# A change to a kernel

A Trainium2 kernel in Tile for eight cores. Each change is traced through the code before it is run; then its result is given, and at the end why.

## The inputs

From the reference program:

~~~python
D_MODEL = 1024
BATCH = 1
SEQ = 256
DEPTH = 2
DEC_BATCH = 1
DEC_SEQ = 256
PAST_LEN = 128
BRANCH_WIDTH = 512
N_BRANCHES = 5
DIFF_HEADS = 4
DIFF_HEAD_DIM = 64
DIFF_V_DIM = 128
PARTIAL_ROPE_DIM = DIFF_HEAD_DIM // 4
ROPE_THETA = 500000.0
SC_KERNEL = 3
CONF_KERNEL = 31
MLA_HEADS = 4
MLA_NOPE = 64
MLA_ROPE = 32
MLA_V = 128
MLA_Q_RANK = 256
MLA_KV_RANK = 128
MLA_ROPE_THETA = 10000.0
MEM_HEADS = 4
MEM_HEAD_DIM = 128
N_MEM = 256
Q_BLOCK = 128
EPS = 1e-6
IN_SPLITS = (
    DIFF_HEADS * 2 * DIFF_HEAD_DIM, DIFF_HEADS * 2 * DIFF_HEAD_DIM, DIFF_HEADS * DIFF_V_DIM, BRANCH_WIDTH,
    BRANCH_WIDTH, BRANCH_WIDTH, BRANCH_WIDTH, BRANCH_WIDTH,
    2 * BRANCH_WIDTH, BRANCH_WIDTH,
    MLA_Q_RANK, MLA_KV_RANK, MLA_ROPE, BRANCH_WIDTH,
    MEM_HEADS * MEM_HEAD_DIM, BRANCH_WIDTH,
    N_BRANCHES * D_MODEL,
)
IN_COLS = sum(IN_SPLITS)
kernel_name = "hybrid_parallel_gated_encoder"
_drawn_inputs = setup_float32
def setup_float32(seed: int = 0) -> dict:
    key = jax.random.key(0)
    ks = jax.random.split(key, 32)
    f32 = jnp.float32
    n = lambda k, shape, s=1.0: (jax.random.normal(k, shape, f32) * s)
    gain = lambda k, shape: 1.0 + 0.02 * jax.random.normal(k, shape, f32)
    return {
        "x_prompt": n(ks[0], (BATCH, SEQ, D_MODEL)),
        "x_sample": n(ks[1], (DEC_BATCH, DEC_SEQ, D_MODEL)),
        "mem_prompt": n(ks[2], (BATCH, N_MEM, D_MODEL)),
        "mem_sample": n(ks[3], (DEC_BATCH, N_MEM, D_MODEL)),
        "norm_pre": gain(ks[4], (DEPTH, D_MODEL)),
        "w_in": n(ks[5], (DEPTH, D_MODEL, IN_COLS), D_MODEL ** -0.5),
        "diff_lambda": n(ks[6], (DEPTH, 4, DIFF_HEAD_DIM), 0.1),
        "diff_subln": gain(ks[7], (DEPTH, DIFF_V_DIM)),
        "sconv_w": n(ks[8], (DEPTH, SC_KERNEL, BRANCH_WIDTH), SC_KERNEL ** -0.5),
        "conf_dw_w": n(ks[9], (DEPTH, CONF_KERNEL, BRANCH_WIDTH), CONF_KERNEL ** -0.5),
        "conf_dw_b": n(ks[10], (DEPTH, BRANCH_WIDTH), 0.02),
        "conf_ln_g": gain(ks[11], (DEPTH, BRANCH_WIDTH)),
        "conf_ln_b": n(ks[12], (DEPTH, BRANCH_WIDTH), 0.02),
        "mla_q_norm": gain(ks[13], (DEPTH, MLA_Q_RANK)),
        "mla_w_uq": n(ks[14], (DEPTH, MLA_Q_RANK, MLA_HEADS * (MLA_NOPE + MLA_ROPE)), MLA_Q_RANK ** -0.5),
        "mla_kv_norm": gain(ks[15], (DEPTH, MLA_KV_RANK)),
        "mla_w_ukv": n(ks[16], (DEPTH, MLA_KV_RANK, MLA_HEADS * (MLA_NOPE + MLA_V)), MLA_KV_RANK ** -0.5),
        "mem_norm": gain(ks[17], (DEPTH, D_MODEL)),
        "mem_w_kv": n(ks[18], (DEPTH, D_MODEL, 2 * MEM_HEADS * MEM_HEAD_DIM), D_MODEL ** -0.5),
        "w_branch": n(ks[19], (DEPTH, N_BRANCHES, BRANCH_WIDTH, D_MODEL), BRANCH_WIDTH ** -0.5),
        "w_out": n(ks[20], (DEPTH, D_MODEL, D_MODEL), D_MODEL ** -0.5),
        "norm_post": gain(ks[21], (DEPTH, D_MODEL)),
    }
def setup_float32(seed=0):
    import zlib
    import numpy as np
    out = dict(_drawn_inputs(seed))
    spreads = {}
    factors = {'diff_subln': 11.534,
     'conf_dw_b': 2.847,
     'conf_ln_g': 14.619,
     'conf_ln_b': 30.85,
     'mla_q_norm': 8.0,
     'mla_kv_norm': 8.0,
     'mem_norm': 8.0}
    for name, (base, spread) in spreads.items():
        noise = np.random.default_rng([zlib.crc32(name.encode()), seed]).standard_normal(out[name].shape)
        drawn = base * np.exp(spread * noise) if base else spread * noise
        out[name] = __import__('jax').numpy.asarray(drawn.astype(out[name].dtype))
    for name, factor in factors.items():
        out[name] = (out[name] * factor).astype(out[name].dtype)
    return out
def setup_inputs():
    return {k: jnp.asarray(v).astype(jnp.bfloat16) for k, v in setup_float32(0).items()}
~~~

## The kernel

This version passes the check below. Parts that the changes do not touch are left out, as marked.

~~~python
import math
from contextlib import ExitStack
import numpy as np
import concourse.bass as bass
from concourse import mybir
from concourse.kernels.custom_comms.operand import DstId, remote_transfer
from concourse.kernels.custom_comms.subchip_allgather import plan
from concourse.libnrt import PhysicalAddress, get_dma_mask_from_physical, logical_to_physical_core_id
BF = mybir.dt.bfloat16
HF = mybir.dt.float16
F32 = mybir.dt.float32
AF = mybir.ActivationFunctionType
ALU = mybir.AluOpType
AX = mybir.AxisListType
P = 128
T = 256
D = 1024
# ... lines 18 to 23 left out
def _rope_consts():
# ... lines 25 to 45 left out
    gsum = (np.arange(P)[:, None] % 32 == np.arange(P)[None, :] % 32).astype(np.float32) / D
# ... lines 47 to 50 left out
        kernel = _Kernel(tc, ins, outs, es)
        with tc.manual_schedule():
            kernel.run()
class _Kernel:
    DOUBLE = ("ga", "gb", "bc", "bx")
    def __init__(self, tc, ins, outs, es):
# ... lines 57 to 61 left out
        self.cst = es.enter_context(tc.sbuf_pool(name="cst", bufs=1))
        self.w1 = es.enter_context(tc.sbuf_pool(name="w1", bufs=1))
        self.wk = es.enter_context(tc.sbuf_pool(name="wk", bufs=2))
# ... lines 65 to 71 left out
        self.S = [dict(), dict()]
        self.flight = []
    def load_x(self, pre):
        x = self.cst.tile([P, 2, 2, T], BF, name=f"own_{pre}")
        for t in range(2):
            for j, n in enumerate(("prompt", "sample")):
                src = self.ins[f"{pre}_{n}"][0].rearrange("(t r i) c -> t r i c", t=2, r=4)[t][bass.ds(self.q, 1)]
                self.nc.sync.dma_start(out=x[:, j, t, :], in_=src.rearrange("o i (g c) -> (o g) i c", g=4))
        return x
    def mine(self, x):
        return x[:, bass.ds(self.st, 1), :, :].rearrange("p a t c -> p (a t) c")
    def load_gain(self):
        self.rows = self.cst.tile([64, 2, P], BF, name="rows")
# ... lines 85 to 93 left out
    def small_loads(self):
        ins, cst = self.ins, self.cst
        qs = bass.ds(self.q * P, P)
        one = lambda ap: ap.rearrange("l (o c) -> o l c", o=1)
        self.rowz = cst.tile([4, 2, P], BF, name="rowz")
        self.gp = cst.tile([P, 2, T], BF, name="gp")
        self.dl = cst.tile([P, 2, 4 * 64], BF, name="dl")
# ... lines 101 to 109 left out
    def hold(self, ap):
        n = self.nheld = getattr(self, "nheld", -1) + 1
        if n == 0:
            self.token = self.cst.tile([1, 128], BF, name="token")
        self.nc.sync.dma_start(out=self.token[0:1, n:n + 1], in_=ap if ap.dtype == BF else ap.bitcast(BF))
    def prep_gain(self, li):
        nc = self.nc
        ps = self.pt.tile([P, 8, P], BF, name="tr")
        nc.tensor.transpose(ps[:, 0, 0:8], self.rows[0:8, li, :], self.identb[0:8, 0:8])
        g = self.cst.tile([P, 8], F32, name=f"gn{li}")
        nc.vector.tensor_copy(g[:], ps[:, 0, 0:8])
        self.S[li]["gn"] = g
# ... lines 122 to 125 left out
    def paced(self, t, src):
# ... lines 127 to 130 left out
        next(self.smalls, None)
    def load_win(self, li, *names):
        cols = dict(ga=C_A, gb=C_B, bc=B_C, bx=B_X, aq=A_Q, ak=A_K, av=A_V, bb=B_B, bz=B_Z, eq=E_Q, cz=C_Z, az=A_Z, dz=D_Z, ez=E_Z)
        for n in names:
            self.wload(li, n, self.ins["w_in"][li], [P, 8, P], bass.ds(self.q * P + cols[n], P))
    def load_latent(self, li):
        self.wload(li, "cq", self.ins["w_in"][li], [P, 8, 416], slice(D_CQ, D_CQ + 416))
    def load_heads(self, li):
# ... lines 139 to 143 left out
    def load_late(self, li):
        for i in range(5):
            self.wload(li, f"g{i}", self.ins["w_in"][li], [P, 8, T], bass.ds(self.q * T + GATES + i * D, T))
        for i in range(5):
            self.wload(li, f"b{i}", self.ins["w_branch"][li][i], [P, 4, T], bass.ds(self.q * T, T))
        t = self.w1.tile([P, 2, D], BF, name="wo")
        self.W[li]["o"] = t
        self.paced(t, self.ins["w_out"][li][bass.ds(self.q * T, T), :].rearrange("(m p) c -> p m c", p=P))
    def rsqrt(self, out, ss, scale):
        nc, (n, m) = self.nc, out.shape
        v = self.sm.tile([P, m], F32, name=f"rv{m}")
        if scale == 1.0:
            nc.vector.tensor_scalar(out=v[0:n], in0=ss, scalar1=EPS, scalar2=None, op0=ALU.add)
        else:
            nc.vector.tensor_scalar(out=v[0:n], in0=ss, scalar1=scale, scalar2=EPS, op0=ALU.mult, op1=ALU.add)
        nc.gpsimd.tensor_tensor(out=out, in0=v[0:n], in1=self.mhalf[0:n, 0:m], op=ALU.pow)
    def row_ss(self, xs, scale):
        nc, n = self.nc, len(xs)
# ... lines 162 to 167 stand in the diff
        nc, n = self.nc, ss.shape[1]
        st = self.pt.tile([P, 512], F32, name="st", tag="tr")
        nc.tensor.matmul(st[:, 0:n], lhsT=self.gsum[:], rhs=ss[:], start=True, stop=True)
        r = self.sm.tile([P, n], F32, name=f"rowr{n}", bufs=3)
        self.rsqrt(r[:], st[:, 0:n], 1.0)
# ... lines 173 to 182 stand in the diff
        for dst, gain in pairs:
            nc.vector.tensor_tensor(out=dst.rearrange("p (g j) i -> p j g i", j=2),
                                    in0=ps[:, 0:2, :].rearrange("p j (g i) -> p j g i", g=4),
                                    in1=gain.rearrange("p (g j) -> p j g", j=2).unsqueeze(3).to_broadcast([P, 2, 4, 32]), op=ALU.mult)
    def prep_first(self, li):
        nc, cst, sl = self.nc, self.cst, self.S[li]
        ps = self.pt.tile([P, 8, P], BF, name="tr")
        nc.tensor.transpose(ps[:, 0, 0:45], self.rows[0:45, li, :], self.identb[0:45, 0:45])
        cv = cst.tile([P, 45], F32, name=f"cv{li}")
        nc.vector.tensor_copy(cv[:], ps[:, 0, 0:45])
        cvd = cst.tile([P, 34], BF, name=f"cvd{li}")
        nc.vector.tensor_scalar_mul(cvd[:, 0:31], cv[:, 8:39], 0.5)
        nc.vector.tensor_copy(cvd[:, 31:34], cv[:, 39:42])
        cvf = cst.tile([P, 34], F32, name=f"cvf{li}")
        nc.vector.tensor_copy(cvf[:], cvd[:])
        sl.update(gl=cv[:, 42:45], dg=cst.tile([P, 34, P], BF, name="dg", bufs=1), cvd=cvd, cvf=cvf)
    def prep_small(self, li):
        nc, cst, sl = self.nc, self.cst, self.S[li]
# ... lines 201 to 203 left out
        dv = cst.tile([P, 4], F32, name=f"dv{li}")
# ... lines 205 to 207 left out
        gph = cst.tile([P, T], BF, name=f"gph{li}")
        nc.vector.tensor_scalar_mul(gph[:], self.gp[:, li, :], 0.5)
        sl.update(dv=dv, gph=gph)
    def diag_act(self, li, a, b):
        sl = self.S[li]
        for j in range(a, b):
            self.nc.scalar.activation(out=sl["dg"][:, j, :], in_=self.identb, func=AF.Copy, scale=sl["cvf"][:, j:j + 1])
    def diag(self, li, a, b, eng=None):
        sl = self.S[li]
        (eng or self.nc.gpsimd).tensor_tensor(out=sl["dg"][:, a:b, :], in0=self.identb.unsqueeze(1).to_broadcast([P, b - a, P]),
                                              in1=sl["cvd"][:, a:b].unsqueeze(2).to_broadcast([P, b - a, P]), op=ALU.mult)
    def prep_lam(self, li):
        nc, sm, sl = self.nc, self.sm, self.S[li]
# ... lines 221 to 224 left out
        for a in range(2):
            nc.vector.scalar_tensor_tensor(out=j[:], in0=dl[:, 2 * a], scalar=1.0, in1=dl[:, 2 * a + 1],
                                           op0=ALU.mult, op1=ALU.mult, accum_out=acc[:, a:a + 1])
        ex = sm.tile([P, 2], F32, name="dle")
        nc.scalar.activation(out=ex[:], in_=acc[:], func=AF.Exp)
        lam = self.cst.tile([P, 1], F32, name=f"lam{li}")
# ... lines 231 to 236 left out
    def projT(self, w, rhs):
        ps = self.pp.tile([P, 512], F32, name="pj")
        o = ps[:, 0:T]
        self.proj(w, rhs, o)
        return o
    def tokmajor(self, lhs, rhs_of_k, nk, name):
# ... lines 243 to 247 left out
        v = self.wk.tile([P, 2, P], HF, name=name, bufs=1)
# ... lines 249 to 255 left out
    def rope_dve(self, raw, rp, n, cos, sin):
        nc = self.nc
        o = self.wk.tile([P, 2, T], HF, name="qk", bufs=1)
        t1 = self.wk.tile([P, 2, T], HF, name="qkt", bufs=1)
        bc = lambda tab: tab[0:n].unsqueeze(1).to_broadcast([n, 2, T])
        nc.vector.tensor_tensor(out=o[0:n], in0=raw[0:n], in1=bc(cos), op=ALU.mult)
        nc.vector.tensor_tensor(out=t1[0:n], in0=rp[0:n], in1=bc(sin), op=ALU.mult)
        nc.vector.tensor_tensor(out=o[0:n], in0=o[0:n], in1=t1[0:n], op=ALU.add)
# ... lines 264 to 268 left out
    def normed(self, p, r):
        pn = self.wk.tile([P, 2, T], HF, name="pn")
        for t in range(2):
            self.nc.vector.tensor_scalar(out=pn[:, t, :], in0=p[:, t, :], scalar1=r[:, t:t + 1], scalar2=None, op0=ALU.mult)
        return pn
    def scores(self, qT, kT, scale):
        nc = self.nc
        sp = self.pa.tile([P, 2, T], F32, name="at")
        for t in range(2):
            nc.tensor.matmul(sp[:, t, :], lhsT=qT[:, t * P:(t + 1) * P], rhs=kT, start=True, stop=True)
        m = self.sm.tile([P, 2], F32, name="m")
        nc.vector.reduce_max(m[:], sp[:], axis=AX.X)
        nm = self.sm.tile([P, 2], F32, name="nm")
        nc.vector.tensor_scalar_mul(nm[:], m[:], -scale)
        p = self.wk.tile([P, 2, T], HF, name="p", bufs=3)
        ssum = self.sm.tile([P, 2], F32, name="ssum", bufs=4)
        for t in range(2):
            nc.scalar.activation(out=p[:, t, :], in_=sp[:, t, :], func=AF.Exp, bias=nm[:, t:t + 1], scale=scale,
                                 accum_out=ssum[:, t:t + 1])
        return p, ssum
    def transp(self, a):
        nc = self.nc
        ps = self.pt.tile([P, 8, P], HF, name="tr")
        for t in range(2):
            for kt in range(2):
                nc.tensor.transpose(ps[:, kt * 2 + t, :], a[:, t, kt * P:(kt + 1) * P], self.ident)
        o = self.wk.tile([P, 2, T], HF, name="aT")
        nc.scalar.copy(out=o[:].rearrange("p a b -> p (a b)"), in_=ps[:, 0:4, :].rearrange("p a b -> p (a b)"))
        return o
    def silu2(self, li, name, hT):
        return self.silu2_tail(name, self.projT(self.W[li][name], hT))
    def silu2_tail(self, name, ps):
        nc = self.nc
        th = self.wk.tile([P, T], BF, name="th")
        nc.scalar.activation(out=th[:], in_=ps, func=AF.Tanh, scale=0.5)
        o = self.wk.tile([P, T], BF, name=f"s2{name}", bufs=1)
        nc.vector.scalar_tensor_tensor(out=o[:], in0=th[:], scalar=1.0, in1=ps, op0=ALU.add, op1=ALU.mult)
        return o
# ... lines 307 to 312 left out
    def settle(self):
        if self.unread:
            self.cc.wait_inc(self.done, 16 * len(self.unread), acquire_for_writing=self.unread, block_collective=True)
        self.unread = []
    def send4(self, cc, slot, dst, src, sem):
        done = self.sent(src)
        for arm in self.tc.SwitchCoreId([mybir.EngineType.Pool], n=128):
            me = plan(4, arm.node_id_4 & 1)[arm.pa.phys]
            cc.remote_dma_fused([remote_transfer(dst_ids=self.to(w.dst), dma_engine_mask=w.engines, remote_sem=sem.sem,
                                                 src=src, dst=slot(me.rank)) for w in me.writes], local_sem=done)
        cc.wait_inc(sem, 16, acquire=[dst], expected_ns=2200)
    def scatter4(self, cc, dst, src, sem):
        for arm in self.tc.SwitchCoreId([mybir.EngineType.Pool], n=128):
            pl = plan(4, arm.node_id_4 & 1)
            me = pl[arm.pa.phys]
            transfers = []
            for w in me.writes:
                rd = pl[w.dst].rank
                engines = [e for e in range(16) if w.engines >> e & 1]
                for g in range(4):
                    transfers.append(remote_transfer(
                        dst_ids=self.to(w.dst), dma_engine_mask=1 << engines[g], remote_sem=sem.sem,
                        src=src[32 * rd:32 * rd + 32, g * T:(g + 1) * T], dst=dst[32 * g:32 * g + 32, me.rank, :]))
            cc.remote_dma_fused(transfers)
        cc.wait_inc(sem, 16, acquire=[dst], expected_ns=2200)
    def send_rank0(self, cc, dst, src, sem):
        for arm in self.tc.SwitchCoreId([mybir.EngineType.Pool], n=128):
            r8 = arm.logical % 8
            p0 = logical_to_physical_core_id(arm.logical - r8, arm.node_id_4 & 1, trn_type="TRN2")
            mask = get_dma_mask_from_physical(arm.pa.phys, p0)
            engines = [e for e in range(16) if mask >> e & 1][:8]
            st, r = r8 // 4, r8 % 4
            cc.remote_dma_fused([remote_transfer(
                dst_ids=self.to(p0), dma_engine_mask=(1 << engines[2 * g]) | (1 << engines[2 * g + 1]), remote_sem=sem.sem,
                src=src[32 * g:32 * g + 32, :], dst=dst[32 * r:32 * r + 32, st, g * T:(g + 1) * T]) for g in range(4)])
            if r8 == 0:
                cc.wait_inc(sem, 64, acquire=[dst], expected_ns=2200)
    def run(self):
        nc, tc, cst, ev = self.nc, self.tc, self.cst, self.ev
        c1, c2 = _rope_consts()
        self.evf = [ev.tile([P, 2, D], BF, name=f"evf{t}") for t in range(2)]
        self.mhalf = cst.tile([P, 8], F32, name="mhalf")
        nc.vector.memset(self.mhalf[:], -0.5)
        warm = cst.tile([P, 1], F32, name="warm")
# ... lines 357 to 370 stand in the diff
        self.cosd, self.sind = table[:, tb:tb + T], table[:, tb + T:tb + 2 * T]
        self.cosm, self.sinm = table[:, tb + 2 * T:tb + 3 * T], table[:, tb + 3 * T:tb + 4 * T]
        self.load_latent(0)
        self.load_first()
        self.load_win(0, "gb")
        self.mrows = cst.tile([8, 2, P], BF, name="mrows")
        self.nc.sync.dma_start(out=self.mrows[:], in_=self.ins["mem_norm"].rearrange("l (k c) -> k l c", c=P))
        self.ownm = self.load_x("mem")
        idb = cst.tile([P, P], BF, name="identb")
        nc.vector.tensor_copy(idb[:], self.ident)
        self.identb = idb[:]
        self.gsum = cst.tile([P, P], F32, name="gsum")
        nc.vector.tensor_copy(self.gsum[:], idn[:, P:2 * P])
        self.evh = ev.tile([P, 8, 8, 32], HF, name="evh")
        self.evm = [ev.tile([P, 8, 8, 32], HF, name=f"evm{li}") for li in range(2)]
        self.evc = ev.tile([P, 4, 4, 2, 32], HF, name="evlat")
        self.evs = ev.tile([P, 4, 4], F32, name="evs")
        self.evx = [ev.tile([P, 4, T], BF, name=f"ev{n}") for n in "abcde"]
        self.evz = [ev.tile([P, 4, T], BF, name=f"evz{t}") for t in range(2)]
        shared = [e[:] for e in [self.evh, *self.evm, self.evc, self.evs, *self.evx, *self.evz, *self.evf]]
        with tc.collective(replica_groups=GROUP, shared_outs=shared, sems=28) as cc:
            self.cc, self.sem, self.unread = cc, iter(cc.sems), []
            self.done = next(self.sem)
            self.hs = cst.tile([P, 2, 8, 32], HF, name="hs")
            self.prep_gain(0)
# ... lines 396 to 403 stand in the diff
            self.load_win(0, "ga", "bc", "bx", "aq", "ak")
            nc.sync.dma_start(out=table[:], in_=nc.inline_tensor(c2, name="ktable")[:])
            self.load_win(0, "av")
            self.load_heads(0)
            self.load_win(0, "bz", "bb")
            self.load_win(0, "az")
            self.load_mem_w(0)
            self.load_win(0, "dz", "eq", "ez", "cz")
# ... lines 412 to 414 left out
        for t in range(2):
            for s in range(2):
                nc.sync.dma_start(out=self.outs[s][0, t * P:(t + 1) * P, :], in_=self.evf[t][:, s, :])
    def send_rows(self, dst, src):
        cc, sem, done = self.cc, next(self.sem), self.sent(src[:])
        for arm in self.tc.SwitchCoreId([mybir.EngineType.Pool], n=128):
            me = plan(4, arm.node_id_4 & 1)[arm.pa.phys]
            transfers = []
            for w in me.writes:
                engines = [e for e in range(16) if w.engines >> e & 1]
                for t in range(2):
                    transfers.append(remote_transfer(
                        dst_ids=self.to(w.dst), dma_engine_mask=(1 << engines[2 * t]) | (1 << engines[2 * t + 1]), remote_sem=sem.sem,
                        src=src[:, t].rearrange("p k i -> p (k i)"), dst=dst[:, 4 * t + me.rank].rearrange("p k i -> p (k i)")))
            cc.remote_dma_fused(transfers, local_sem=done)
        cc.wait_inc(sem, 16, acquire=[dst[:]], expected_ns=2600)
    def H(self, t=None):
        a, b = (0, 8) if t is None else (4 * t, 4 * t + 4)
        return lambda k: self.evh[:, a:b, k, :]
    def contiguous(self, src, name):
        c = self.wk.tile([P, 8, 2, P], HF, name=name, bufs=1)
# ... lines 436 to 439 left out
    def mem_a(self):
        nc = self.nc
        gm = []
        for li in range(2):
            ps = self.pt.tile([P, 8, P], BF, name="tr")
            nc.tensor.transpose(ps[:, 0, 0:8], self.mrows[:, li, :], self.identb[0:8, 0:8])
            gm.append(self.cst.tile([P, 8], F32, name=f"gm{li}"))
            nc.vector.tensor_copy(gm[li][:], ps[:, 0, 0:8])
        x = self.mine(self.ownm)
        return x, gm, self.row_rms([x[:, t, :] for t in range(2)], 1.0)
# ... lines 450 to 456 stand in the diff
        mc = self.contiguous(self.evm[li], "tokc")
        kep = self.projT(self.W[li]["mk"], lambda k: self.evm[li][:, :, k, :])
        ke = self.wk.tile([P, T], HF, name="ke", bufs=1)
        self.nc.scalar.copy(out=ke[:], in_=kep)
        return mc, ke
    def mem_v(self, li, mc):
# ... lines 463 to 466 left out
    def latent_mm(self, li, ps, t):
        for k in range(8):
            self.nc.tensor.matmul(ps[32 * t:32 * t + 32, 0:416], lhsT=self.hs[:, t, k, :], rhs=self.W[li]["cq"][:, k, :],
                                  start=(k == 0), stop=(k == 7))
    def latent_a(self, li, ps):
        nc, wk, sm, gl = self.nc, self.wk, self.sm, self.S[li]["gl"]
        jk = wk.tile([P, 384], BF, name="jk", tag="junk")
        ss = sm.tile([P, 2], F32, name="ss2")
        nc.scalar.activation(out=jk[0:64, 0:256], in_=ps[0:64, 0:256], func=AF.Square, scale=1.0 / 16, accum_out=ss[0:64, 0:1])
        nc.scalar.activation(out=jk[0:64, 256:384], in_=ps[0:64, 256:384], func=AF.Square, scale=1.0 / math.sqrt(128.0),
                             accum_out=ss[0:64, 1:2])
        r = sm.tile([P, 2], F32, name="r2")
        self.rsqrt(r[0:64], ss[0:64], 1.0)
        c = wk.tile([P, 416], HF, name="cn", bufs=1)
        nc.scalar.copy(out=c[0:64, 384:416], in_=ps[0:64, 384:416])
        nc.vector.tensor_scalar(out=c[0:64, 0:256], in0=ps[0:64, 0:256], scalar1=r[0:64, 0:1], scalar2=None, op0=ALU.mult)
        nc.vector.tensor_scalar(out=c[0:64, 256:384], in0=ps[0:64, 256:384], scalar1=r[0:64, 1:2], scalar2=None, op0=ALU.mult)
        return c
    def latent_b(self, li, c):
        nc, wk, gl = self.nc, self.wk, self.S[li]["gl"]
        tp = self.pt.tile([P, 8, P], HF, name="tr")
# ... lines 488 to 490 left out
        cs = wk.tile([P, 4, 64], HF, name="cs", bufs=1)
        nc.vector.memset(cs[:, 3, :], 0.0)
        nc.vector.tensor_tensor(out=cs[:, 0:3, :], in0=tp[:, 0:3, 0:64], in1=gl.unsqueeze(2).to_broadcast([P, 3, 64]),
                                op=ALU.mult)
        nc.scalar.copy(out=cs[64:96, 3, :], in_=tp[64:96, 3, 0:64])
        view = self.evc[:].rearrange("p r s t i -> p r (s t i)")
        self.send4(self.cc, lambda r: view[:, r, :], self.evc[:], cs[:].rearrange("p s t -> p (s t)"), next(self.sem))
    def lat(self, s, n=P):
        return self.evc[0:n, :, s, :, :].rearrange("p r t i -> p t r i")
    def out_rows(self, li, t, yb):
        nc, w = self.nc, self.W[li]
        zb = self.wk.tile([P, D], BF, name="zb", bufs=1)
        for h in range(2):
            zp = self.pp.tile([P, 512], F32, name="pj")
            for m in range(2):
                nc.tensor.matmul(zp[:], lhsT=yb[:, m * P:(m + 1) * P], rhs=w["o"][:, m, h * 512:(h + 1) * 512],
                                 start=(m == 0), stop=(m == 1))
            (nc.scalar.copy if h == 0 else nc.vector.tensor_copy)(out=zb[:, h * 512:(h + 1) * 512], in_=zp[:])
        return zb
    def post_a1(self, li, t):
# ... lines 511 to 536 stand in the diff
    def layer(self, li):
        nc, tc, wk, sm, cc = self.nc, self.tc, self.wk, self.sm, self.cc
        w, sl = self.W[li], self.S[li]
        evs, evx = self.evs, self.evx
        H = self.H()
        v32 = lambda ap: ap.rearrange("p (t r i) -> p t r i", t=2, r=4)
        names = (("gb", "ga"), ("bc", "bx"), ("aq", "ak"))
        pairs = [None] * 3
        def pair(n, t=None):
            if pairs[n] is None:
                pairs[n] = self.pp.tile([P, 2, T], F32, name="pr", tag="pj")
            for j in range(2):
                o = pairs[n][:, j, :] if t is None else pairs[n][:, j, t * P:(t + 1) * P]
                self.proj(w[names[n][j]], self.H(t), o)
        hc = wk.tile([P, 8, 2, P], HF, name="tokc", bufs=1)
# ... lines 552 to 554 left out
        def va_mm(ps, t):
            for k in range(8):
                nc.tensor.matmul(ps[:, t * P:(t + 1) * P], lhsT=hc[:, k, t, :], rhs=w["av"][:, k, :], start=(k == 0), stop=(k == 7))
        def va_out(ps):
            va = wk.tile([P, 2, P], HF, name="va", bufs=1)
            nc.scalar.copy(out=va[:].rearrange("p a b -> p (a b)"), in_=ps[:, 0:T])
            return va
        cin = wk.tile([P, T + 30], HF, name="cin", bufs=1)
        bin_ = wk.tile([P, T + 2], BF, name="bin", bufs=1)
        raw = wk.tile([P, 2, T], HF, name="raw")
        def pair_c():
            gb, ga = pairs[0][:, 0, :], pairs[0][:, 1, :]
            th = wk.tile([P, T], BF, name="th")
            nc.scalar.activation(out=th[:], in_=gb, func=AF.Tanh, scale=0.5)
            nc.vector.scalar_tensor_tensor(out=cin[:, 15:15 + T], in0=th[:], scalar=1.0, in1=ga, op0=ALU.add, op1=ALU.mult)
        def pair_b():
            bcs = wk.tile([P, T], BF, name="bcs", bufs=1)
            nc.scalar.copy(out=bcs[:], in_=pairs[1][:, 0, :])
            nc.vector.tensor_tensor(out=bin_[:, 1:1 + T], in0=bcs[:], in1=pairs[1][:, 1, :], op=ALU.mult)
# ... lines 574 to 576 left out
            nc.vector.memset(bin_[:, 0:1], 0.0)
            nc.vector.memset(bin_[:, T + 1:T + 2], 0.0)
        lps = self.po.tile([P, 512], F32, name="po")
        if li == 0:
            for t in range(2):
                self.latent_mm(li, lps, t)
            self.prep_first(0)
# ... lines 584 to 618 stand in the diff
            self.latent_mm(li, lps, 1)
            lat = self.latent_a(li, lps)
            pair(0, 1)
            self.latent_b(li, lat)
            pair_c()
            pair(1, 1)
            pair_b()
            pair(2, 1)
            nc.scalar.copy(out=raw[:], in_=pairs[2][:])
# ... lines 628 to 630 left out
        dg = sl["dg"]
        ups = self.po.tile([P, 512], F32, name="po")
        def conv(a, b):
            for j in range(a, b):
                nc.tensor.matmul(ups[:, 0:T], lhsT=dg[:, j, :], rhs=cin[:, j:j + T], start=(j == 0), stop=(j == 30))
        conv(0, 8)
# ... lines 637 to 642 stand in the diff
            self.prep_lam(1)
        dv, lam = sl["dv"], sl["lam"]
        conv(8, 31)
        u = wk.tile([P, T], HF, name="u", bufs=1)
        u2 = wk.tile([P, T], BF, name="u2", bufs=1)
        if li == 0:
# ... lines 649 to 654 left out
        nc.vector.tensor_tensor(out=u2[:], in0=u[:], in1=u[:], op=ALU.mult)
        bz = self.silu2(li, "bz", H)
        bb = self.projT(w["bb"], H)
# ... lines 658 to 668 left out
        self.send4(cc, lambda r: evs[:, r, :], evs[:], stm[:], next(self.sem))
        bbz = wk.tile([P, T], BF, name="bbz", bufs=1)
        nc.vector.scalar_tensor_tensor(out=bbz[:], in0=bb, scalar=0.5, in1=bz[:], op0=ALU.mult, op1=ALU.mult)
        omb = wk.tile([P, T], BF, name="omb", bufs=1)
        nc.vector.tensor_tensor(out=omb[:], in0=bbz[:], in1=sb_ps[:, 0:T], op=ALU.mult)
        self.send4(cc, lambda r: evx[1][:, r, :], evx[1][:], omb[:], next(self.sem))
# ... lines 675 to 680 left out
        rawd = wk.tile([P, 2, T], HF, name="raw")
        nc.vector.tensor_copy(v32(rawd[64:96, 1, :]), self.evc[64:96, :, 3, :, :].rearrange("p r t i -> p t r i"))
        ckv = wk.tile([P, T], HF, name="ckv", bufs=1)
# ... lines 684 to 686 left out
        az_ps = self.projT(w["az"], H)
        rs = [self.recip(s) for p, s in pr]
        lr = sm.tile([P, 2], F32, name="lr")
        nc.vector.tensor_scalar(out=lr[:], in0=rs[1][:], scalar1=lam[:], scalar2=None, op0=ALU.mult)
        acomb = wk.tile([P, 2, T], HF, name="acomb", bufs=1)
        for t in range(2):
            tmp = wk.tile([P, T], HF, name="atmp")
            nc.vector.tensor_scalar(out=tmp[:], in0=pr[1][0][:, t, :], scalar1=lr[:, t:t + 1], scalar2=None, op0=ALU.mult)
            nc.vector.scalar_tensor_tensor(out=acomb[:, t, :], in0=pr[0][0][:, t, :], scalar=rs[0][:, t:t + 1],
                                           in1=tmp[:], op0=ALU.mult, op1=ALU.subtract)
        rp = self.rope_mm(rawd, 96, self.rotm)
        az = self.silu2_tail("az", az_ps)
# ... lines 699 to 706 stand in the diff
            ke, ve = self.kv1
# ... lines 708 to 713 stand in the diff
            for kt in range(2):
                nc.tensor.matmul(oa[:, t * P:(t + 1) * P], lhsT=aT[:, kt, t * P:(t + 1) * P], rhs=va[:, kt, :],
                                 start=(kt == 0), stop=(kt == 1))
        ssa = sm.tile([P, 2], F32, name="ssa")
        jka = wk.tile([P, T], BF, name="jka", tag="junk")
        for t in range(2):
            nc.scalar.activation(out=jka[:, t * P:(t + 1) * P], in_=oa[:, t * P:(t + 1) * P], func=AF.Square,
                                 accum_out=ssa[:, t:t + 1])
        sts = wk.tile([P, 4], F32, name="sts", bufs=1)
        nc.vector.tensor_reduce(out=sts[:], in_=evs[:].rearrange("p r f -> p f r"), axis=AX.X, op=ALU.add)
        mv = wk.tile([P, 4], F32, name="mvv", bufs=1)
        nc.vector.tensor_scalar_mul(mv[:], sts[:], 1.0 / 512)
        var = wk.tile([P, 2], F32, name="var", bufs=1)
        nc.vector.tensor_tensor(out=var[:], in0=mv[:, 0:2], in1=mv[:, 0:2], op=ALU.mult)
        nc.vector.tensor_sub(var[:], mv[:, 2:4], var[:])
# ... lines 729 to 737 stand in the diff
        self.rsqrt(ra[:], ssa[:], 1.0 / 128)
        on = wk.tile([P, T], HF, name="on", bufs=1)
        for t in range(2):
            nc.vector.tensor_scalar(out=on[:, t * P:(t + 1) * P], in0=oa[:, t * P:(t + 1) * P], scalar1=ra[:, t:t + 1],
                                    scalar2=None, op0=ALU.mult)
        nc.vector.tensor_tensor(out=cols[:, 2:4], in0=cols[:, 0:2], in1=mv[:, 0:2], op=ALU.mult)
        chi = wk.tile([P, 4], BF, name="chi", bufs=1)
# ... lines 745 to 753 stand in the diff
            nc.tensor.matmul(bcp[:, j, :], lhsT=clo[:, j:j + 1].to_broadcast([P, P]), rhs=self.identb, start=False, stop=True)
        otp = self.pt.tile([P, 8, P], HF, name="tr")
        for t in range(2):
            nc.tensor.transpose(otp[:, t, :], on[:, t * P:(t + 1) * P], self.ident)
        un = wk.tile([P, T], F32, name="un", bufs=1)
        nc.vector.tensor_tensor(out=un[:], in0=u[:], in1=bcp[:, 0:2, :].rearrange("p a b -> p (a b)"), op=ALU.mult)
        nc.vector.tensor_tensor(out=un[:], in0=un[:], in1=bcp[:, 2:4, :].rearrange("p a b -> p (a b)"), op=ALU.subtract)
        cz = self.silu2_tail("cz", cz_ps)
        thc = wk.tile([P, T], BF, name="thc", bufs=1)
        nc.scalar.activation(out=thc[:], in_=un[:], func=AF.Tanh, scale=dv[:, 1:2], bias=dv[:, 2:3])
        oma = wk.tile([P, T], BF, name="oma", bufs=1)
        nc.vector.scalar_tensor_tensor(out=oma[:], in0=otp[:, 0:2, :].rearrange("p a b -> p (a b)"), scalar=dv[:, 0:1],
                                       in1=az[:], op0=ALU.mult, op1=ALU.mult)
        self.send4(cc, lambda r: evx[0][:, r, :], evx[0][:], oma[:], next(self.sem))
        def values(pT, v, z, i):
# ... lines 769 to 772 left out
            nc.vector.scalar_tensor_tensor(out=om[:], in0=ps[:, 0:T], scalar=0.5, in1=z[:], op0=ALU.mult, op1=ALU.mult)
# ... lines 774 to 776 left out
        def gates(t, group):
            ps = self.pp.tile([P, 512], F32, name="pj")
            for j, i in enumerate(order[group]):
                for m in range(2):
                    o = ps[:, (2 * j + m) * P:(2 * j + m + 1) * P]
                    for k in range(8):
                        nc.tensor.matmul(o, lhsT=w[f"g{i}"][:, k, m * P:(m + 1) * P], rhs=self.evh[:, 4 * t:4 * t + 4, k, :],
                                         start=(k == 0), stop=(k == 7))
            n = T * len(order[group])
            g = wk.tile([P, n], BF, name=f"tg{group}")
            nc.scalar.activation(out=g[:], in_=ps[:, 0:n], func=AF.Tanh, scale=0.5)
            if group == 0:
                nc.vector.tensor_scalar(out=g[:], in0=g[:], scalar1=1.0, scalar2=None, op0=ALU.add)
            tg[t, group] = g
        def branch(t, group):
            ps = self.pp.tile([P, 512], F32, name="pj")
            for j, i in enumerate(order[group]):
                for m in range(2):
                    o = ps[:, (2 * j + m) * P:(2 * j + m + 1) * P]
                    for k in range(4):
                        nc.tensor.matmul(o, lhsT=w[f"b{i}"][:, k, m * P:(m + 1) * P], rhs=evx[i][:, k, t * P:(t + 1) * P],
                                         start=(k == 0), stop=(k == 3))
            g = tg[t, group]
            if group == 0:
                bs = wk.tile([P, 2 * T], BF, name="bs", bufs=1)
                nc.scalar.copy(out=bs[:], in_=ps[:])
                pr = wk.tile([P, 2 * T], BF, name="prod", bufs=1)
                nc.gpsimd.tensor_tensor(out=pr[:], in0=bs[:], in1=g[:], op=ALU.mult)
                ysum[t] = wk.tile([P, T], F32, name="ysum")
                nc.gpsimd.tensor_tensor(out=ysum[t][:], in0=pr[:, 0:T], in1=pr[:, T:2 * T], op=ALU.add)
            elif group == 1:
                yt = wk.tile([P, 2 * T], F32, name="yt2", bufs=1)
                nc.vector.scalar_tensor_tensor(out=yt[:], in0=g[:], scalar=1.0, in1=ps[:], op0=ALU.add, op1=ALU.mult)
                ysum[t, 1] = wk.tile([P, T], F32, name="ysum1", bufs=1)
                nc.vector.tensor_tensor(out=ysum[t, 1][:], in0=yt[:, 0:T], in1=yt[:, T:2 * T], op=ALU.add)
                nc.vector.tensor_tensor(out=ysum[t][:], in0=ysum[t][:], in1=ysum[t, 1][:], op=ALU.add)
            else:
                yt = wk.tile([P, T], F32, name="yt")
                nc.vector.scalar_tensor_tensor(out=yt[:], in0=g[:], scalar=1.0, in1=ps[:, 0:T], op0=ALU.add, op1=ALU.mult)
                yb = wk.tile([P, T], BF, name="yb")
                nc.vector.tensor_tensor(out=yb[:], in0=ysum[t][:], in1=yt[:], op=ALU.add)
                return yb
        omd = values(pTd, vd, dz, 3)
        self.send4(cc, lambda r: evx[3][:, r, :], evx[3][:], omd[:], next(self.sem))
        re = self.recip(se)
        pne = self.normed(pe, re)
        nc.vector.tensor_scalar(out=un[:], in0=un[:], scalar1=dv[:, 1:2], scalar2=dv[:, 2:3], op0=ALU.mult, op1=ALU.add)
        uc = wk.tile([P, T], BF, name="uc", bufs=1)
        nc.vector.scalar_tensor_tensor(out=uc[:], in0=thc[:], scalar=1.0, in1=un[:], op0=ALU.add, op1=ALU.mult)
        omc = wk.tile([P, T], BF, name="omc", bufs=1)
        nc.vector.scalar_tensor_tensor(out=omc[:], in0=uc[:], scalar=0.5, in1=cz[:], op0=ALU.mult, op1=ALU.mult)
        self.send4(cc, lambda r: evx[2][:, r, :], evx[2][:], omc[:], next(self.sem))
        gates(0, 0)
        pTe = self.transp(pne)
        gates(0, 1)
        ome = values(pTe, ve, ez, 4)
        self.send4(cc, lambda r: evx[4][:, r, :], evx[4][:], ome[:], next(self.sem))
        if li == 0:
# ... lines 835 to 837 left out
            self.load_win(1, "gb")
            self.diag(1, 16, 34, nc.vector)
        gates(0, 2)
        def hold_for(ap, *loads):
            if li == 0:
                self.hold(ap)
                for f, *a in loads:
                    f(1, *a)
        branch(0, 0)
# ... lines 847 to 880 stand in the diff
~~~

## The check

Each version is built for the chip and then run in the instruction-level simulator with its race detector on. The run must end, and the outputs must be finite and agree with the reference within bounds. A version can fail by a data race, a semaphore race, a deadlock, NaN or inf, wrong values, a read of memory that it has not written, or a refusal by the build. The simulator fills memory that was never written with NaN and refuses most reads of bytes that still belong to an earlier tile. Tile gives a tile its slot at its first write; tiles of one tag take their slots in the order in which the code first writes them, while other ready work may be reordered; a deadlock over slots is found when the kernel is built.

## Change 1, to the kernel above

~~~diff
--- before.py
+++ after.py
@@ -162,6 +162,10 @@
         ss = self.sm.tile([P, n], F32, name=f"rowss{n}")
         for t, x in enumerate(xs):
             jk = self.wk.tile([P, T], BF, name="rowjk", tag="junk")
+            if t == 1:
+                nc.vector.scalar_tensor_tensor(out=jk[:], in0=x, scalar=scale * scale, in1=x, op0=ALU.mult, op1=ALU.mult,
+                                               accum_out=ss[:, t:t + 1])
+                continue
             nc.scalar.activation(out=jk[:], in_=x, func=AF.Square, scale=scale, accum_out=ss[:, t:t + 1])
         return ss
     def row_r(self, ss):
@@ -173,10 +177,12 @@
         return r
     def row_rms(self, xs, scale):
         return self.row_r(self.row_ss(xs, scale))
-    def rows_T(self, x, r, pairs):
+    def rows_hb(self, x, r):
+        hb = self.wk.tile([P, T], HF, name="hb")
+        self.nc.vector.tensor_scalar(out=hb[:], in0=x, scalar1=r, scalar2=None, op0=ALU.mult)
+        return hb
+    def rows_T(self, hb, pairs):
         nc = self.nc
-        hb = self.wk.tile([P, T], HF, name="hb")
-        nc.vector.tensor_scalar(out=hb[:], in0=x, scalar1=r, scalar2=None, op0=ALU.mult)
         ps = self.pt.tile([P, 8, P], HF, name="tr")
         for j in range(2):
             nc.tensor.transpose(ps[:, j, :], hb[:, j * P:(j + 1) * P], self.ident)
@@ -357,14 +363,12 @@
         nc.scalar.activation(out=warm[:], in_=self.mhalf[:, 0:1], func=AF.Exp)
         self.ones = cst.tile([P, 1], BF, name="ones")
         nc.vector.memset(self.ones[:], 1.0)
-        for t in range(2):
-            nc.vector.memset(self.evf[t][:], 0.0)
+        own = self.load_x("x")
         idn = cst.tile([P, 2 * P], HF, name="idn")
         nc.sync.dma_start(out=idn[:], in_=nc.inline_tensor(c1, name="kident")[:])
         self.ident = idn[:, 0:P]
         self.load_gain()
         self.smalls = iter(())
-        own = self.load_x("x")
         table = cst.tile([P, 2 * P + 4 * T], HF, name="table")
         tb = 2 * P
         self.rotd, self.rotm = table[:, 0:P], table[:, P:tb]
@@ -396,8 +400,9 @@
             x = self.mine(own)
             self.x = [x[:, t, :] for t in range(2)]
             r = self.row_rms(self.x, 1.0)
+            hb = [self.rows_hb(self.x[t], r[:, t:t + 1]) for t in range(2)]
             for t in range(2):
-                self.rows_T(self.x[t], r[:, t:t + 1], [(self.hs[:, t], self.S[0]["gn"][:])])
+                self.rows_T(hb[t], [(self.hs[:, t], self.S[0]["gn"][:])])
             self.send_rows(self.evh, self.hs)
             self.hold(self.hs[0:1, 1, 7, 31:32])
             self.smalls = self.small_loads()
@@ -450,7 +455,7 @@
     def mem_b(self, x, gm, r):
         self.ms = [self.wk.tile([P, 2, 8, 32], HF, name=f"ms{li}", bufs=1) for li in range(2)]
         for t in range(2):
-            self.rows_T(x[:, t, :], r[:, t:t + 1], [(self.ms[li][:, t], gm[li][:]) for li in range(2)])
+            self.rows_T(self.rows_hb(x[:, t, :], r[:, t:t + 1]), [(self.ms[li][:, t], gm[li][:]) for li in range(2)])
         for li in range(2):
             self.send_rows(self.evm[li], self.ms[li])
     def mem_k(self, li):
@@ -511,26 +516,28 @@
         sp = self.pa.tile([P, 512], F32, name="sp", tag="at")
         for r in range(4):
             self.nc.tensor.matmul(sp[:, 0:T], lhsT=self.identb, rhs=self.evz[t][:, r, :], start=(r == 0), stop=(r == 3))
-        self.sp = sp, self.row_ss([sp[:, 0:T]], 0.5)
+        ss = self.row_ss([sp[:, 0:T]], 0.5)
+        sg = self.wk.tile([P, T], F32, name="sg", tag="yt")
+        self.nc.vector.tensor_tensor(out=sg[:], in0=sp[:, 0:T], in1=self.S[li]["gph"][:], op=ALU.mult)
+        self.sg = sg, ss
     def post_a2(self, li, t):
         nc, wk = self.nc, self.wk
-        sp, ss = self.sp
+        sg, ss = self.sg
         rz = self.row_r(ss)
-        zr = wk.tile([P, T], F32, name="zr", tag="yt")
-        nc.vector.scalar_tensor_tensor(out=zr[:], in0=sp[:, 0:T], scalar=rz[:], in1=self.S[li]["gph"][:], op0=ALU.mult, op1=ALU.mult)
         if li == 1:
-            fin = wk.tile([P, T], BF, name="fin")
-            nc.vector.tensor_tensor(out=fin[:], in0=self.x[t], in1=zr[:], op=ALU.add)
-            self.send_rank0(self.cc, self.evf[t][:], fin, next(self.sem))
-            return
-        x1 = self.cst.tile([P, T], F32, name=f"x1_{t}")
-        nc.vector.tensor_tensor(out=x1[:], in0=self.x[t], in1=zr[:], op=ALU.add)
-        self.x[t] = x1[:]
-        self.ssn = self.row_ss([x1[:]], 1.0)
-    def post_a3(self, li, t):
+            o = wk.tile([P, T], BF, name="fin")
+        else:
+            o = self.cst.tile([P, T], F32, name=f"x1_{t}")
+        nc.vector.scalar_tensor_tensor(out=o[:], in0=sg[:], scalar=rz[:], in1=self.x[t], op0=ALU.mult, op1=ALU.add)
+        if li == 1:
+            self.send_rank0(self.cc, self.evf[t][:], o, next(self.sem))
+        self.x[t] = o[:]
+    def post_ss(self, t):
+        self.ssn = self.row_ss([self.x[t]], 1.0)
+    def post_a3(self):
         self.rnext = self.row_r(self.ssn)
     def post_b(self, t):
-        self.rows_T(self.x[t], self.rnext[:], [(self.hs[:, t], self.S[1]["gn"][:])])
+        self.rows_T(self.rows_hb(self.x[t], self.rnext[:]), [(self.hs[:, t], self.S[1]["gn"][:])])
         view = self.evh[:].rearrange("p a k i -> p a (k i)")
         self.send4(self.cc, lambda r: view[:, 4 * t + r, :], self.evh[:, 4 * t:4 * t + 4],
                    self.hs[:, t].rearrange("p k i -> p (k i)"), next(self.sem))
@@ -584,35 +591,33 @@
             lat = self.latent_a(li, lps)
             pads()
             pair(0)
-            mem = self.mem_a()
             self.latent_b(li, lat)
             pair_c()
             self.diag(0, 0, 9)
             self.diag(0, 18, 26, nc.vector)
             pair(1)
-            self.mem_b(*mem)
             self.diag(0, 9, 18)
             pair_b()
             self.diag(0, 26, 34, nc.vector)
-            self.prep_first(1)
-            self.prep_gain(1)
             hcopy(0)
             hcopy(1)
             pair(2)
             nc.scalar.copy(out=raw[:], in_=pairs[2][:])
+            mem = self.mem_a()
         else:
+            self.post_a1(0, 1)
             self.latent_mm(li, lps, 0)
             pads()
-            self.post_a1(0, 1)
+            self.post_a2(0, 1)
+            self.post_ss(1)
             pair(0, 0)
-            self.post_a2(0, 1)
+            self.post_a3()
             pair(1, 0)
-            self.post_a3(0, 1)
-            pair(2, 0)
             self.post_b(1)
             self.hold(self.hs[0:1, 1, 7, 31:32])
-            self.load_win(1, "eq", "ez", "cz")
+            self.load_win(1, "bz", "bb", "az", "dz", "eq", "ez", "cz")
             self.load_late(1)
+            pair(2, 0)
             hcopy(0)
             vps = self.pa.tile([P, 512], F32, name="vps", tag="at")
             va_mm(vps, 0)
@@ -637,6 +642,11 @@
         rp = self.rope_mm(raw, P, self.rotd)
         qk = self.rope_dve(raw, rp, P, self.cosd, self.sind)
         if li == 0:
+            self.mem_b(*mem)
+            self.prep_first(1)
+            self.prep_gain(1)
+            for t in range(2):
+                nc.gpsimd.memset(self.evf[t][:], 0.0)
             self.prep_small(0)
             self.prep_small(1)
             self.prep_lam(0)
@@ -699,8 +709,6 @@
         qkd = self.rope_dve(rawd, rp, 96, self.cosm, self.sinm)
         vd = self.tokmajor(lambda k, t: ckv[:, t * P:(t + 1) * P], lambda k: w["ukv"][:, 0, 64:192], 1, "vd")
         dz_ps = self.projT(w["dz"], H)
-        aT = self.transp(acomb)
-        dz = self.silu2_tail("dz", dz_ps)
         if li == 0:
             mc, ke = self.mem_k(0)
         else:
@@ -708,6 +716,9 @@
         eqp = self.projT(w["eq"], H)
         eq = wk.tile([P, T], HF, name="eq", bufs=1)
         nc.scalar.copy(out=eq[:], in_=eqp)
+        aT = self.transp(acomb)
+        dz = self.silu2_tail("dz", dz_ps)
+        ez_ps = self.projT(w["ez"], H)
         pd, sd = self.scores(qkd[0:96, 0, :], qkd[0:96, 1, :], 96.0 ** -0.5)
         oa = self.po.tile([P, 512], F32, name="po")
         for t in range(2):
@@ -729,9 +740,9 @@
         cols = wk.tile([P, 4], F32, name="cols", bufs=1)
         self.rsqrt(cols[:, 0:2], var[:], 1.0)
         pe, se = self.scores(eq[:], ke[:], 128.0 ** -0.5)
-        ez_ps = self.projT(w["ez"], H)
         if li == 0:
             ve = self.mem_v(0, mc)
+        ez = self.silu2_tail("ez", ez_ps)
         rd = self.recip(sd)
         pnd = self.normed(pd, rd)
         ra = sm.tile([P, 2], F32, name="ra")
@@ -745,9 +756,8 @@
         nc.vector.tensor_copy(chi[:], cols[:])
         clo = wk.tile([P, 4], BF, name="clo", bufs=1)
         nc.vector.tensor_sub(clo[:], cols[:], chi[:])
+        cz_ps = self.projT(w["cz"], H)
         pTd = self.transp(pnd)
-        ez = self.silu2_tail("ez", ez_ps)
-        cz_ps = self.projT(w["cz"], H)
         bcp = self.pa.tile([P, 4, P], F32, name="at")
         for j in range(4):
             nc.tensor.matmul(bcp[:, j, :], lhsT=chi[:, j:j + 1].to_broadcast([P, P]), rhs=self.identb, start=True, stop=False)
@@ -847,34 +857,28 @@
         branch(0, 1)
         gates(1, 0)
         yb = branch(0, 2)
-        gates(1, 2)
+        gates(1, 1)
         zb = self.out_rows(li, 0, yb)
         self.settle()
         self.scatter4(cc, self.evz[0][:], zb, next(self.sem))
         hold_for(zb[0:1, D - 1:D], (self.load_win, "ga", "bc", "bx", "aq"))
+        branch(1, 0)
+        branch(1, 1)
+        gates(1, 2)
+        yb = branch(1, 2)
+        self.post_a1(li, 0)
         if li == 0:
-            branch(1, 0)
-            gates(1, 1)
-            branch(1, 1)
-            self.post_a1(li, 0)
-            yb = branch(1, 2)
+            self.post_a2(0, 0)
+        zb = self.out_rows(li, 1, yb)
+        self.scatter4(cc, self.evz[1][:], zb, next(self.sem))
+        if li == 0:
+            self.post_ss(0)
             mc, ke = self.mem_k(1)
-            self.post_a2(li, 0)
-            zb = self.out_rows(li, 1, yb)
-            self.post_a3(li, 0)
-            self.scatter4(cc, self.evz[1][:], zb, next(self.sem))
-            hold_for(zb[0:1, D - 1:D], (self.load_win, "ak", "av"), (self.load_heads,), (self.load_win, "bz", "bb"))
+            self.post_a3()
             self.kv1 = ke, self.mem_v(1, mc)
             self.post_b(0)
-            hold_for(self.hs[0:1, 0, 7, 31:32], (self.load_win, "az", "dz"))
+            hold_for(self.hs[0:1, 0, 7, 31:32], (self.load_win, "ak", "av"), (self.load_heads,))
         else:
-            branch(1, 0)
-            gates(1, 1)
-            branch(1, 1)
-            yb = branch(1, 2)
-            self.post_a1(1, 0)
-            zb = self.out_rows(li, 1, yb)
-            self.scatter4(cc, self.evz[1][:], zb, next(self.sem))
             self.post_a2(1, 0)
             self.post_a1(1, 1)
             self.post_a2(1, 1)
~~~

### Trace

1. The hunks, in order.
- `row_ss`: trip t=1 moves from a ScalarE Square to a VectorE `scalar_tensor_tensor` with `accum_out`.
- `rows_T` is split into `rows_hb` (tag "hb", two slots) and the transposes.
- `run`: the two `memset(self.evf[t][:], 0.0)` on VectorE are removed; `load_x("x")` moves up. Both `hb` are made before the transposes. `mem_b` follows the split.
- `post_a1` forms `sg` (tag "yt") from PSUM `sp`; `post_a2` fuses scale and residual; `post_ss` and `post_a3` are separated.
- Layer head: `mem_a` is later; `post_a1`, `post_a2`, `pair(2,0)` and weight loads are reordered.
- After `rope_dve`, layer 0: `mem_b`, `prep_first(1)`, `prep_gain(1)` and `nc.gpsimd.memset(self.evf[t][:], 0.0)`.
- Middle: `aT`, `dz`, `ez_ps`, `ez`, `cz_ps` are reordered (tags "tr", "pj").
- Tail: the gates, branches, posts and loads are reordered.

2. `row_ss`: is the new form legal and equal? ScalarE gives the sum of (scale·x)²; the new line gives the sum of (x·scale²)·x. With scale 1.0 they agree. Only two-element lists reach t=1, from `row_rms`, and those inputs are in SBUF. The call on PSUM `sp` has one element and stays on ScalarE, so no VectorE instruction takes two PSUM inputs. Closed.

3. `rows_hb`: can two live `hb` block? `wk` has `bufs=2`; hb[0] and hb[1] take slots 0 and 1. The next request, in `mem_b`, comes after both sets of transposes. Within `mem_b` each `hb` is consumed by its own `rows_T`. Closed.

4. `post_a1`/`post_a2` arithmetic. Old: x + (sp·rz)·gph. New: sg = sp·gph, then sg·rz + x. These are equal up to fp32 rounding. `sg` uses F32 [P,256], the shape of "yt"; in the tail, `yt` of `branch(1, 2)` is consumed by the `yb` line before `post_a1` writes `sg`. `sp` is read by the Square and the multiply, both traced, and then released. For li=1 `self.x[t] = o[:]` is not used afterwards in the printed lines. Closed.

5. Are layer 1's weights all loaded before use? The first `hold_for` gives ga, bc, bx, aq; the second ak, av and heads; the layer-1 head gives bz, bb, az, dz, eq, ez, cz and `load_late`; gb stays in the tail. `pair(2, 0)` reads aq and ak, both issued in layer 0. bz, bb, az, dz are first read after the head's load. No name is lost. Closed on the printed lines; the load of cq is not shown and its lines are not altered.

6. PSUM slots in "pj": does the reordered middle wait on itself? Layer 1 holds `pairs[0]`, `pairs[1]`, `pairs[2]` at once, so the tag has at least three slots. In layer 0 the new order is dz_ps, kep, eqp: three. `ke` and `eq` are copied and `dz` is formed before ez_ps is written. ez_ps then stays live over `mem_v` as before, and `ez` is now formed before cz_ps. No request needs a slot whose release comes later in the code. Closed.

7. Moved `mem_a`/`mem_b`: `self.ownm` and `mrows` are loaded in `run`; `r` is "rowr2" with three slots; `mem_b` still precedes `mem_k(0)`, which reads `evm[0]`. `prep_first(1)` writes only cv, cvd and cvf; "dg" takes its slot at the first diagonal write, after layer 0's convolution. Closed.

8. Second `zb` (`bufs=1`): is it rewritten while the first scatter reads it? The tail is now `scatter4`, branches, `post_a1`, `out_rows`, which is layer 1's former relative order too. The builder's tracking of a remote source without `local_sem` is not printed; nothing new can be shown here.

9. `evf`: who writes these bytes, and what orders the writers? Formerly the zeroing stood before `with tc.collective(replica_groups=GROUP, shared_outs=shared, sems=28)`, and `shared` includes `*self.evf`. Entry to the collective therefore came after the zeroing on every core. Now it is a Pool instruction inside layer 0, after entry.

10. On rank 0 the same bytes are written remotely: `dst=dst[32 * r:32 * r + 32, st, g * T:(g + 1) * T]`, with `st, r = r8 // 4, r8 % 4`. Rank 5, for example, writes partitions 32–63, st=1, for g=0..3, which is all 1024 columns. The memset covers [128, 2, 1024], so the byte ranges overlap.

11. Is rank 5's write ordered after rank 0's memset? For ranks 0–3 a chain exists: rank 0 zeroes, later sends through `send4`/`scatter4`, and its peers consume that before their final send. For ranks 4–7 every earlier exchange uses `plan(4, ...)`, a group of four, and `st` selects prompt or sample through `mine`. The two groups exchange nothing in the printed code before `send_rank0`. So no semaphore leads from rank 0's memset to rank 5's write.

12. Does a local wait close it? `cc.wait_inc(sem, 64, acquire=[dst])` on rank 0 orders arrivals before the output DMA, and says nothing to the sender about the memset. `settle` waits on this core's own sources. The Trainium skill says engines synchronise only through semaphores. In elapsed time the memset is almost a whole layer earlier, which is likelihood and not order. The remaining possible closer is a ready signal from the collective that would follow a memset traced after entry; no printed line shows one.

13. Weighing. Arithmetic, slots, loads and operands close. The one open access is the zeroing of `evf` inside the collective against remote writes from the other group of four. The values would most likely be right, so a failure would come from the race detector. The forecast is a data race on `evf` at rank 0; a pass would need the collective's ready signal to cover that memset.

Verdict before the run: it fails with a data race (chance of passing: 36 in 100).

### Result

The version failed with a data race.

~~~text
concourse.bass_interp.WorkerRaceCondition: Worker process crashed during simulation: 1 (exit code 1)
Worker 1 raised bass_rust.RaceCondition: Multi-core race on evf0_130: prior op issued by core 0, current op issued by core 6 (detected on core 0)
WRITE(evf0_130) without proper synchronization with prior op WRITE(evf0_130) which is core 0 Pool instruction #11, but this WRITE is only synchronized with core 0 Pool instructions through #4.
Prior Instruction I-1013 :  PL Memset out=[dt.bfloat16@evf0_130_set:[[2048, 128], [1, 2048]]] mode=Const constant=0  layer=timed_kernel
Current Instruction I-5211 :  PL RemoteDMAHostgenTriggerAnt wait:S[monotonic_255]>=R[Pool_monotonic_255_cnt] out=[dt.bfloat16@evf0_130_set+132096:[[2048, 32], [1, 256]], dt.bfloat16@evf0_130_set+132352:[[2048, 32], [1, 256]], dt.bfloat16@evf0_130_set+132608:[[2048, 32], [1, 256]], dt.bfloat16@evf0_130_set+132864:[[2048, 32], [1, 256]]] in=[dt.bfloat16@fin_5208_set:[[256, 32], [1, 256]], dt.bfloat16@fin_5208_set+8192:[[256, 32], [1, 256]], dt.bfloat16@fin_5208_set+16384:[[256, 32], [1, 256]], dt.bfloat16@fin_5208_set+24576:[[256, 32], [1, 256]]] local_sem_update=SyncUpdate(sync_type='semaphore' [cut]
Prior Instruction Traceback:
File "kernel.py", line 53, in kernel
kernel.run()
File "kernel.py", line 418, in run
self.layer(0)
File "kernel.py", line 649, in layer
nc.gpsimd.memset(self.evf[t][:], 0.0)
~~~

## Trying a fix

Steps 9 to 12 found this fault: prior write is core 0's Pool memset #11 of `evf0_130`; core 6's `send_rank0` writes at 132096 = 64·2048 + 1024 (r=2, st=1), synchronized only through #4. The zeroing must precede collective entry; Pool can keep it. The current instruction's line is cut.

~~~diff
--- before.py
+++ after.py
@@ -364,4 +364,6 @@
         self.ones = cst.tile([P, 1], BF, name="ones")
         nc.vector.memset(self.ones[:], 1.0)
+        for t in range(2):
+            nc.gpsimd.memset(self.evf[t][:], 0.0)
         own = self.load_x("x")
         idn = cst.tile([P, 2 * P], HF, name="idn")
@@ -646,6 +648,4 @@
             self.prep_first(1)
             self.prep_gain(1)
-            for t in range(2):
-                nc.gpsimd.memset(self.evf[t][:], 0.0)
             self.prep_small(0)
             self.prep_small(1)
~~~

Both memsets now precede `with tc.collective(...)`, so entry should order them before every core's remote writes, as it did for the former VectorE zeroing. They stay off VectorE, as the change intended. No tile, slot or semaphore count is added. The remaining risks are that entry covers a Pool write less well than a VectorE one, and a fault hidden behind this race; the race arose in the last sends to rank 0, so little code remains unrun. Chance of passing: 90 in 100.

The patched version passed the check.

The patched version passed; it was not run on a chip. The run confirms that zeroing on Pool before entry satisfies the detector, and no second fault showed. The patch cures the fault, adds no extra order to the layers, and gives up only the late place of the zeroing. "The zeroing must precede collective entry" is too strong: a signal from core 0 that covers the completed memset, and that each of the four cores outside its group waits for before its `send_rank0`, would also order it.

## Why change 1 failed

The message gives the rule: a remote write to bytes that their own core has written must be synchronized with that earlier write. A wait on the receiving core holds that core's later accesses, not the sender.

Before the change, the zeroing stood ahead of `with tc.collective(...)`, with `*self.evf` in `shared`, so entry carried it to all senders.

On a chip the memset would most likely be finished nearly two layers before core 6's write, but that is likelihood and not order.

The trace in hindsight. The forecast was right. Steps 9 to 11 decided it. Step 10's sample was rank 5; the message names core 6, under the same arithmetic.

Step 12 is false in "almost a whole layer earlier": the memset follows `rope_dve` in layer 0 and the write is in layer 1's tail, nearly two layers. Step 6's "now" in "`ez` is now formed before cz_ps" wrongly suggests a change: the removed lines already had that order. Step 7 is false in "writes only cv, cvd and cvf": `prep_first(1)` also writes a PSUM tile named "tr".

Step 11 rested on the imported `plan` and the left-out setting of `self.st`; its chain for ranks 0–3 was not tested by itself. The result settles step 12's doubt: no ready signal covers Pool #11. The patched version's pass bears out step 9's reading that entry comes after zeroing placed before it, here for a Pool write too.

To carry over. When the initialisation of a shared buffer moves past entry to a collective, check for each remote writer, including those outside the small exchange groups, which signal orders its write after that initialisation.
